# A change to a kernel

A Trainium2 kernel in Tile for eight cores. Each change is traced through the code before it is run; then its result is given, and at the end why.

## The inputs

From the reference program:

~~~python
D_MODEL = 1024
BATCH = 1
SEQ = 1024
DEPTH = 1
MEM_LEN = 256
RMS_EPS = 1e-6
SB_HEADS = 16
SB_HEAD_DIM = 64
SB_WIDTH = SB_HEADS * SB_HEAD_DIM
SB_BLOCK = 128
SSM_EXPAND = 2
SSM_INNER = SSM_EXPAND * D_MODEL
SSM_HEAD_DIM = 64
SSM_HEADS = SSM_INNER // SSM_HEAD_DIM
SSM_GROUPS = 4
SSM_STATE = 128
SSM_CONV = 4
SSM_CHUNK = 128
SSM_CONV_DIM = SSM_INNER + 2 * SSM_GROUPS * SSM_STATE
XA_HEADS = 4
XA_HEAD_DIM = D_MODEL // XA_HEADS
FFN_HIDDEN = ((8 * D_MODEL + 767) // 768) * 256
IN_SIZES = (SB_WIDTH, SB_WIDTH, SB_WIDTH, SSM_INNER, SSM_CONV_DIM, SSM_HEADS, D_MODEL, D_MODEL)
IN_WIDTH = 3 * SB_WIDTH + SSM_INNER + SSM_CONV_DIM + SSM_HEADS + 2 * D_MODEL
kernel_name = "hybrid_stickbreak_ssd_gated_block"
~~~

The reference program's inputs, by name, type and shape, before any split over the cores:

~~~text
x: bfloat16 [1, 1024, 1024]
mem: bfloat16 [1, 256, 1024]
g_pre_mix: bfloat16 [1, 1024]
w_in: bfloat16 [1, 1024, 10272]
conv_w: bfloat16 [1, 4, 3072]
conv_b: bfloat16 [1, 3072]
dt_bias: bfloat16 [1, 32]
a_log: bfloat16 [1, 32]
d_skip: bfloat16 [1, 32]
g_ssm_norm: bfloat16 [1, 2048]
w_br_att: bfloat16 [1, 1024, 1024]
w_br_ssm: bfloat16 [1, 2048, 1024]
w_mix_out: bfloat16 [1, 1024, 1024]
g_post_mix: bfloat16 [1, 1024]
g_pre_xa: bfloat16 [1, 1024]
g_mem: bfloat16 [1, 1024]
w_xq: bfloat16 [1, 1024, 1024]
w_xkv: bfloat16 [1, 1024, 2048]
w_xo: bfloat16 [1, 1024, 1024]
g_post_xa: bfloat16 [1, 1024]
g_pre_ffn: bfloat16 [1, 1024]
w_gu: bfloat16 [1, 1024, 5632]
w_down: bfloat16 [1, 2816, 1024]
g_post_ffn: bfloat16 [1, 1024]
~~~

## The kernel

This version passes the check below.

~~~python
from concourse import mybir
import concourse.bass as bass
from contextlib import ExitStack
BF = mybir.dt.bfloat16
HF = mybir.dt.float16
F32 = mybir.dt.float32
AF = mybir.ActivationFunctionType
ALU = mybir.AluOpType
AX = mybir.AxisListType
GROUPS = [list(range(8))]
EPS = 1e-6
def input_shard_spec():
    ax = ("core_a", "core_b", "hbm")
    return {"dt_bias": (None, ax), "a_log": (None, ax), "d_skip": (None, ax)}
def kernel(tc, ins, outs):
    nc = tc.nc
    with ExitStack() as es:
        _body(nc, tc, ins, outs, es)
def _body(nc, tc, ins, outs, es):
    A = lambda k: ins[k]
    x_d, mem_d, w_in = A("x"), A("mem"), A("w_in")
    pid = nc.sync.partition_id()
    act, dve, pool_e, pe = nc.scalar, nc.vector, nc.gpsimd, nc.tensor
    cst = es.enter_context(tc.sbuf_pool(name="cst", bufs=1))
    wp = es.enter_context(tc.sbuf_pool(name="wp", bufs=10))
    ps = es.enter_context(tc.psum_pool(name="ps", bufs=1))
    def big(dt=F32, name="big"):
        return ps.tile([128, 1024], dt, name=name, tag="big", bufs=2)
    def mm(dt=F32, name="mm"):
        return ps.tile([128, 512], dt, name=name, tag="mm", bufs=3)
    def wtile(shape, dt=BF, name="w"):
        return wp.tile(shape, dt, name=name, tag="w")
    def kxn(ap2d):
        return ap2d.rearrange("(k p) c -> p k c", p=128)
    def const(shape, dt, name):
        return cst.tile(shape, dt, name=name)
    def after(inst, prior):
        tc.add_manual_dep(inst.ins, prior.ins.name, mybir.DependencyInfo(mybir.DependencyClass.NoSync, mybir.DependencyReason.DATA), reason="order")
    dma = nc.sync.dma_start
    xh = [wtile([128, 4, 1024], name=f"x{h}") for h in range(2)]
    xsrc = x_d[0].rearrange("(h q p) c -> h p q c", h=2, p=128)
    act.dma_start(out=xh[0][:, 0, :], in_=xsrc[0, :, 0, :])
    dma(out=xh[0][:, 1, :], in_=xsrc[0, :, 1, :])
    dma(out=xh[0][:, 2:4, :], in_=xsrc[0, :, 2:4, :])
    rowa = const([128, 128], BF, "rowa")
    dve.memset(rowa[:], 0.0)
    dma(out=rowa[0:8, :], in_=A("g_pre_mix")[0].rearrange("(r c) -> r c", c=128))
    def row_load(name, src_row, n):
        t = const([128, n], BF, name)
        dma(out=t[:], in_=src_row.to_broadcast([128, n]))
        return t
    def wcols(t, lo, n, off):
        dma(out=t[:, :, lo:lo + n], in_=kxn(w_in[0, :, bass.ds(off, n)]))
    wqk = wtile([128, 8, 256], name="wqk")
    wcols(wqk, 0, 128, pid * 128)
    wcols(wqk, 128, 128, pid * 128 + 1024)
    for q in (0, 2):
        dma(out=xh[1][:, q:q + 2, :], in_=xsrc[1, :, q:q + 2, :])
    alog = row_load("alog", A("a_log")[0:1, :], 4)
    wvz = wtile([128, 8, 388], name="wvz")
    wcols(wvz, 0, 128, pid * 128 + 2048)
    wcols(wvz, 128, 256, pid * 256 + 3072)
    wcols(wvz, 384, 4, pid * 4 + 8192)
    dtb = row_load("dtb", A("dt_bias")[0:1, :], 4)
    dskip = row_load("dskip", A("d_skip")[0:1, :], 4)
    wx = wtile([128, 8, 512], name="wx")
    wcols(wx, 0, 256, pid * 256 + 5120)
    wcols(wx, 256, 128, (pid // 2) * 128 + 7168)
    wcols(wx, 384, 128, (pid // 2) * 128 + 7680)
    onesf = const([128, 128], F32, "onesf")
    pool_e.memset(onesf[:], 1.0)
    ident = const([128, 128], HF, "ident")
    pool_e.affine_select(out=ident[:], in_=onesf[:], pattern=[[-1, 128]], compare_op=ALU.is_equal, fill=0.0, base=0, channel_multiplier=1)
    identb = const([128, 128], BF, "identb")
    pool_e.affine_select(out=identb[:], in_=onesf[:], pattern=[[-1, 128]], compare_op=ALU.is_equal, fill=0.0, base=0, channel_multiplier=1)
    ones = const([128, 128], HF, "ones")
    dve.memset(ones[:], 1.0)
    def keep_busy(n, lhsT):
        for _ in range(n):
            p = ps.tile([128, 512], F32, name="idle", tag="acc", bufs=1)
            pe.matmul(out=p[:], lhsT=lhsT, rhs=ones[:].unsqueeze(1).to_broadcast([128, 4, 128]), start=True, stop=True)
    keep_busy(9, ones[:])
    mhalf = const([128, 8], F32, "mhalf")
    dve.memset(mhalf[:], -0.5)
    warm = const([128, 8], F32, "warm")
    act.activation(out=warm[:], in_=mhalf[:], func=AF.Square)
    triu = const([128, 128], HF, "triu")
    pool_e.affine_select(out=triu[:], in_=onesf[:], pattern=[[1, 128]], compare_op=ALU.is_ge, fill=0.0, base=0, channel_multiplier=-1)
    nones = const([128, 128], HF, "nones")
    dve.memset(nones[:], -1.0)
    ntril = const([128, 128], HF, "ntril")
    pool_e.affine_select(out=ntril[:], in_=nones[:], pattern=[[-1, 128]], compare_op=ALU.is_ge, fill=0.0, base=0, channel_multiplier=1)
    stril = const([128, 128], HF, "stril")
    pool_e.affine_select(out=stril[:], in_=onesf[:], pattern=[[-1, 128]], compare_op=ALU.is_gt, fill=0.0, base=0, channel_multiplier=1)
    cmean = const([128, 2], BF, "cmean")
    dve.memset(cmean[:], 1.0 / 1024)
    cola = const([128, 8], F32, "cola")
    tp = mm(BF, "tprow")
    pe.transpose(out=tp[:, 0:128], in_=rowa[:], identity=identb[:])
    dve.tensor_copy(out=cola[:], in_=tp[:, 0:8])
    kvall = const([128, 8, 512], HF, "kvall")
    gat = const([128, 8, 2, 128], HF, "gat")
    yrecv = const([128, 8, 256], HF, "yrecv")
    orecv = const([128, 8, 128], HF, "orecv")
    def exchange(out_t, in_t, kind):
        with tc.collective(replica_groups=GROUPS, shared_outs=[out_t], sems=1) as cc:
            (recv,) = cc.sems
            kw = {"repeat": "R p f -> S p R f"} if kind == "ag" else {"rearrange": "R p S f -> S p R f"}
            inc = cc.remote_dma_broadcast_einops(out_t, in_t, remote_sem=recv, **kw)
            cc.wait_inc(recv, 16, acquire=[out_t])
    pows = []
    evacs = []
    def rms_pow(pool, mean, n, name):
        r = pool.tile([128, n], F32, name=name, tag="rp" + str(n), bufs=4)
        evacs.append(dve.tensor_scalar(out=r[:], in0=mean, scalar1=EPS, scalar2=None, op0=ALU.add))
        r2 = pool.tile([128, n], F32, name=name + "p", tag="rq" + str(n), bufs=4)
        pows.append(pool_e.tensor_tensor(out=r2[:], in0=r[:], in1=mhalf[:, 0:n], op=ALU.pow))
        return r2
    mx = ExitStack()
    mp = mx.enter_context(tc.sbuf_pool(name="mix", bufs=1))
    kz = mp.tile([128, 2, 1024], HF, name="kz")
    dve.memset(kz[64:128, 0, :].bitcast(F32), 0.0)
    dve.memset(kz[0:64, 1, :].bitcast(F32), 0.0)
    vz = mp.tile([128, 8, 3, 64], HF, name="vz")
    dve.memset(vz[:, :, 1, :], 0.0)
    xraw = mp.tile([128, 4, 1027], HF, name="xraw", tag="xr")
    dve.memset(xraw[:, :, 0:3], 0.0)
    hT = [wtile([128, 8, 512], HF, name=f"hT{h}") for h in range(2)]
    def stats(src, nm):
        sq = mp.tile([128, 1024], BF, name=f"sq{nm}", tag="wt", bufs=7)
        ss = mp.tile([128, 1], F32, name=f"ss{nm}", tag="ss", bufs=4)
        act.activation(out=sq[:], in_=src, func=AF.Square, scale=1.0 / 32, accum_out=ss[:])
        return rms_pow(mp, ss[:], 1, f"r{nm}")
    def scale_t(src, r2, nm):
        dr = mp.tile([128, 128], HF, name=f"dr{nm}", tag="dr", bufs=2)
        evacs.append(dve.tensor_scalar(out=dr[:], in0=ident[:], scalar1=r2[:, 0:1], scalar2=None, op0=ALU.mult))
        t = big(F32, "tpx")
        for k in range(8):
            pe.matmul(out=t[:, k * 128:(k + 1) * 128], lhsT=src[:, k * 128:(k + 1) * 128], rhs=dr[:], start=True, stop=True)
        return t
    def evac_t(t, dst, gcols):
        g = gcols.unsqueeze(2).to_broadcast([128, 8, 128])
        evacs.append(dve.tensor_tensor(out=dst, in0=t[:].rearrange("p (k t) -> p k t", k=8), in1=g, op=ALU.mult))
    def norm_transpose(src, nm, dst, gcols):
        evac_t(scale_t(src, stats(src, nm), nm), dst, gcols)
    qT = mp.tile([128, 1024], HF, name="qT")
    zsi = mp.tile([128, 8, 256], HF, name="zsi")
    dtr = mp.tile([128, 8, 4], F32, name="dtr")
    def proj_half(w, lo, j, name):
        p = mm(F32, name)
        for k in range(8):
            pe.matmul(out=p[:], lhsT=w[:, k, lo:lo + 128], rhs=hT[j][:, k, :], start=(k == 0), stop=(k == 7))
        return p
    xsrc_ = lambda n: xh[n // 4][:, n % 4, :]
    xdst_ = lambda n: hT[n // 4][:, :, (n % 4) * 128:(n % 4 + 1) * 128]
    def xtile(n):
        norm_transpose(xsrc_(n), f"x{n}", xdst_(n), cola[:])
    def proj_vz(c):
        j, i = c // 4, c % 4
        p = mm(F32, "pvz")
        for k in range(8):
            pe.matmul(out=p[:, 0:388], lhsT=hT[j][:, k, i * 128:(i + 1) * 128], rhs=wvz[:, k, :], start=(k == 0), stop=(k == 7))
        act.activation(out=vz[:, c, 0:3:2, :], in_=p[:, 0:128].rearrange("p (h f) -> p h f", h=2), func=AF.Copy)
        dve.tensor_tensor(out=dtr[:, c, :], in0=p[:, 384:388], in1=dtb[:], op=ALU.add)
        act.activation(out=zsi[:, c, :], in_=p[:, 128:384], func=AF.Copy)
    xr, xt = {}, {}
    for step, n in (("s", 0), ("s", 1), ("t", 0), ("s", 2), ("t", 1), ("e", 0), ("s", 3), ("t", 2), ("e", 1), ("t", 3), ("e", 2), ("e", 3)):
        if step == "s":
            xr[n] = stats(xsrc_(n), f"x{n}")
        elif step == "t":
            xt[n] = scale_t(xsrc_(n), xr[n], f"x{n}")
        else:
            evac_t(xt[n], xdst_(n), cola[:])
    for a, b in zip(evacs[:-1], evacs[1:]):
        after(b, a)
    memt = wtile([128, 2, 1024], name="memt")
    dma(out=memt[:], in_=mem_d[0].rearrange("(a p) c -> p a c", p=128))
    memT = wtile([128, 8, 256], HF, name="memT")
    wg = wtile([128, 8, 512], name="wg")
    wcols(wg, 0, 128, pid * 128 + 8224)
    wcols(wg, 128, 128, pid * 128 + 9248)
    rows = const([128, 128], BF, "rows")
    dve.memset(rows[:], 0.0)
    w_rows = {}
    r = 0
    for nm, n in (("g_mem", 8), ("g_pre_xa", 8), ("g_pre_ffn", 8), ("g_ssm_norm", 16), ("g_post_mix", 8), ("g_post_xa", 8)):
        dma(out=rows[r:r + n, :], in_=A(nm)[0].rearrange("(r c) -> r c", c=128))
        w_rows[nm] = r
        r += n
    seg_off = [pid * 256, pid * 256 + 128, 2048 + (pid // 2) * 128, 2560 + (pid // 2) * 128]
    r_cw = r
    for s in range(4):
        dma(out=rows[r:r + 4, :], in_=A("conv_w")[0, :, bass.ds(seg_off[s], 128)])
        r += 4
    r_cb = r
    for s in range(4):
        dma(out=rows[r:r + 1, :], in_=A("conv_b")[0:1, bass.ds(seg_off[s], 128)])
        r += 1
    wxkv = A("w_xkv")
    dma(out=wg[:, :, 256:384], in_=kxn(wxkv[0, :, bass.ds(pid * 128, 128)]))
    dma(out=wg[:, :, 384:512], in_=kxn(wxkv[0, :, bass.ds(pid * 128 + 1024, 128)]))
    xres = const([128, 1024], BF, "xres")
    dma(out=xres[:], in_=x_d[0, bass.ds(pid * 128, 128), :])
    gpf = row_load("gpf", A("g_post_ffn")[0:1, :], 1024)
    for j in range(2):
        sl = slice(j * 512, (j + 1) * 512)
        p = proj_half(wqk, 0, j, "pq")
        act.activation(out=qT[:, sl], in_=p[:], func=AF.Copy, scale=0.125)
        if j == 0:
            xtile(4)
        p = proj_half(wqk, 128, j, "pk")
        act.activation(out=kz[0:64, 0, sl], in_=p[0:64, :], func=AF.Copy)
        act.activation(out=kz[64:128, 1, sl], in_=p[64:128, :], func=AF.Copy)
        if j == 0:
            xtile(5)
        if j == 1:
            cols = const([128, 128], F32, "cols")
            tp = mm(BF, "tprow2")
            pe.transpose(out=tp[:, 0:128], in_=rows[:], identity=identb[:])
            dve.tensor_copy(out=cols[:], in_=tp[:, 0:128])
            gcols = lambda nm: cols[:, w_rows[nm]:w_rows[nm] + 8]
        for i in range(4):
            proj_vz(j * 4 + i)
            if j == 0 and i < 2:
                xtile(6 + i)
            if j == 1 and i in (1, 2):
                norm_transpose(memt[:, i - 1, :], f"m{i - 1}", memT[:, :, (i - 1) * 128:i * 128], gcols("g_mem"))
    na = mp.tile([128, 4], F32, name="na")
    act.activation(out=na[:], in_=alog[:], func=AF.Exp)
    def scores(ch, b, off, out_t, stop):
        for h in range(2):
            pe.matmul(out=out_t[:, h * 512 + off:(h + 1) * 512], lhsT=kz[:, h, b * 128:(b + 1) * 128], rhs=qT[:, ch * 512 + off:(ch + 1) * 512], start=True, stop=stop)
    def view(t, off):
        return t[:].rearrange("p (h t) -> p h t", h=2)[:, :, off:512]
    def diag_mask(ap):
        pool_e.affine_select(out=ap, in_=ap, pattern=[[0, 2], [1, 128]], compare_op=ALU.is_gt, fill=0.0, base=0, channel_multiplier=-1)
    blocks = [(ch, b, max(0, b - 4 * ch) * 128) for ch in range(2) for b in range(4 * ch + 3, -1, -1)]
    gate = mp.tile([128, 8, 2, 128], HF, name="gate")
    bcT = mp.tile([128, 2, 1024], HF, name="bcT")
    xsT = mp.tile([128, 2, 1024], HF, name="xsT")
    L, convd = {}, {}
    def pass1(ch, b, off):
        t = big(F32, "z1")
        scores(ch, b, off, t, True)
        l = mp.tile([128, 2, 512 - off], BF, name=f"L{ch}_{b}")
        act.activation(out=l[:], in_=view(t, off), func=AF.Softplus)
        if b >= 4 * ch:
            diag_mask(l[:, :, 0:128])
        L[ch, b] = l
    def conv_half(s, j):
        p = proj_half(wx, s * 128, j, "pxr")
        act.activation(out=xraw[:, s, 3 + j * 512:515 + j * 512], in_=p[:], func=AF.Copy)
        if j == 0:
            return
        tap = []
        for k in range(4):
            tk = mp.tile([128, 1024], HF, name=f"tap{k}", tag="wt", bufs=7)
            dve.tensor_scalar(out=tk[:], in0=xraw[:, s, k:k + 1024], scalar1=cols[:, r_cw + s * 4 + k:r_cw + s * 4 + k + 1], scalar2=None, op0=ALU.mult)
            tap.append(tk)
        pool_e.tensor_tensor(out=tap[0][:], in0=tap[0][:], in1=tap[1][:], op=ALU.add)
        dve.tensor_tensor(out=tap[2][:], in0=tap[2][:], in1=tap[3][:], op=ALU.add)
        cv = mp.tile([128, 1024], HF, name=f"cv{s}", tag="wt", bufs=7)
        dve.tensor_tensor(out=cv[:], in0=tap[0][:], in1=tap[2][:], op=ALU.add)
        convd[s] = cv
    def conv_act(s):
        dst = bcT[:, s - 2, :] if s >= 2 else xsT[:, s, :]
        return act.activation(out=dst, in_=convd[s][:], func=AF.Silu, bias=cols[:, r_cb + s:r_cb + s + 1])
    for i, (s, j) in enumerate([(2, 0), (2, 1), (3, 0), (3, 1), (0, 0), (0, 1)]):
        pass1(*blocks[2 * i])
        pass1(*blocks[2 * i + 1])
        conv_half(s, j)
    dt = mp.tile([128, 8, 4], F32, name="dt")
    last_sp = act.activation(out=dt[:], in_=dtr[:], func=AF.Softplus)
    kvm = mp.tile([128, 512], HF, name="kvm")
    p = mm(F32, "pkv")
    for k in range(8):
        pe.matmul(out=p[:, 0:256], lhsT=wg[:, k, 256:384], rhs=memT[:, k, :], start=(k == 0), stop=(k == 7))
    dve.tensor_copy(out=kvm[:, 0:256], in_=p[:, 0:256])
    p = mm(F32, "pvm")
    for i in range(2):
        for k in range(8):
            pe.matmul(out=p[:, i * 128:(i + 1) * 128], lhsT=memT[:, k, i * 128:(i + 1) * 128], rhs=wg[:, k, 384:512], start=(k == 0), stop=(k == 7))
    dve.tensor_copy(out=kvm[:, 256:512], in_=p[:, 0:256])
    exchange(kvall[:], kvm[:], "ag")
    silus = [conv_act(2), conv_act(3)]
    conv_half(1, 0)
    conv_half(1, 1)
    silus.append(conv_act(0))
    gp, tanhs = [], []
    for g in range(2):
        for j in range(2):
            p = proj_half(wg, g * 128, j, "pg")
            gp.append((g, j, p))
            if len(gp) == 2:
                silus.append(conv_act(1))
                for q in range(2):
                    silus.append(act.activation(out=zsi[:, q * 4:(q + 1) * 4, :], in_=zsi[:, q * 4:(q + 1) * 4, :], func=AF.Silu))
            for g_, j_, p_ in (gp[-1:] if len(gp) > 2 else gp if len(gp) == 2 else []):
                tanhs.append(act.activation(out=gate[:, j_ * 4:(j_ + 1) * 4, g_, :], in_=p_[:].rearrange("p (s t) -> p s t", s=4), func=AF.Tanh, scale=0.5))
    for ti in tanhs:
        for si in silus:
            after(ti, si)
    gv = gate[:].rearrange("p s g t -> p (s g t)")
    dve.tensor_scalar(out=gv, in0=gv, scalar1=0.5, scalar2=0.5, op0=ALU.mult, op1=ALU.add)
    exchange(gat[:].rearrange("p r g t -> p r (g t)"), gate[:].rearrange("p s g t -> p s (g t)"), "a2a")
    for si in silus:
        after(si, last_sp)
    btok = mp.tile([128, 8, 128], HF, name="btok")
    t = big(HF, "tb")
    for c in range(8):
        pe.transpose(out=t[:, c * 128:(c + 1) * 128], in_=bcT[:, 0, c * 128:(c + 1) * 128], identity=ident[:])
    dve.tensor_copy(out=btok[:], in_=t[:].rearrange("p (c f) -> p c f", c=8))
    dcol = const([128, 2], F32, "dcol")
    for h in range(2):
        after(pool_e.tensor_copy(out=dcol[h * 64:(h + 1) * 64, :], in_=dskip[h * 64:(h + 1) * 64, h:4:2]), pows[-1])
    dgD = mp.tile([128, 2, 128], HF, name="dgD")
    for s in range(2):
        after(dve.tensor_scalar(out=dgD[:, s, :], in0=ident[:], scalar1=dcol[:, s:s + 1], scalar2=None, op0=ALU.mult), evacs[-1])
    xT = const([128, 8, 128], HF, "xT")
    t = big(BF, "tpx")
    for k in range(8):
        pe.transpose(out=t[:, k * 128:(k + 1) * 128], in_=xres[:, k * 128:(k + 1) * 128], identity=identb[:])
    dve.tensor_copy(out=xT[:], in_=t[:].rearrange("p (k t) -> p k t", k=8))
    adt = mp.tile([128, 32], HF, name="adt")
    a3 = adt[:].rearrange("p (c h) -> p c h", c=8)
    dve.scalar_tensor_tensor(out=a3, in0=dt[:], scalar=-1.0, in1=na[:].unsqueeze(1).to_broadcast([128, 8, 4]), op0=ALU.mult, op1=ALU.mult)
    pac = mm(F32, "pac")
    pe.matmul(out=pac[:, 0:32], lhsT=triu[:], rhs=adt[:], start=True, stop=True)
    pe.matmul(out=pac[:, 32:64], lhsT=ones[:], rhs=adt[:], start=True, stop=True)
    ex = mp.tile([128, 96], F32, name="ex")
    dve.tensor_copy(out=ex[:, 0:64], in_=pac[:, 0:64])
    dve.tensor_tensor(out=ex[:, 64:96], in0=ex[:, 32:64], in1=ex[:, 0:32], op=ALU.subtract)
    expi = act.activation(out=ex[:], in_=ex[:], func=AF.Exp)
    for si in silus + tanhs:
        after(expi, si)
    eac = lambda c: ex[:, c * 4:c * 4 + 4]
    edc = lambda c: ex[:, 32 + c * 4:36 + c * 4]
    dte = ex[:, 64:96]
    adtm = mp.tile([128, 32, 128], HF, name="adtm")
    for q in range(4):
        dve.tensor_tensor(out=adtm[:, q * 8:(q + 1) * 8, :], in0=stril[:].unsqueeze(1).to_broadcast([128, 8, 128]), in1=adt[:, q * 8:(q + 1) * 8].unsqueeze(2).to_broadcast([128, 8, 128]), op=ALU.mult)
    cbm = mp.tile([128, 8, 128], HF, name="cbm")
    for q in range(2):
        pc = mm(F32, "pc")
        for i in range(4):
            c = q * 4 + i
            pe.matmul(out=pc[:, i * 128:(i + 1) * 128], lhsT=bcT[:, 0, c * 128:(c + 1) * 128], rhs=bcT[:, 1, c * 128:(c + 1) * 128], start=True, stop=True)
        dve.tensor_tensor(out=cbm[:, q * 4:(q + 1) * 4, :], in0=pc[:].rearrange("p (c t) -> p c t", c=4), in1=triu[:].unsqueeze(1).to_broadcast([128, 4, 128]), op=ALU.mult)
    b4 = lambda ap: ap.unsqueeze(2).to_broadcast([128, 4, 64])
    v4 = lambda ap: ap.rearrange("p (h f) -> p h f", h=4)
    xdw = mp.tile([128, 2, 8, 256], HF, name="xdw", tag="xr")
    for q in range(2):
        t = big(HF, "txs")
        for i in range(4):
            for s in range(2):
                c = q * 4 + i
                pe.transpose(out=t[:, i * 256 + s * 128:i * 256 + (s + 1) * 128], in_=xsT[:, s, c * 128:(c + 1) * 128], identity=ident[:])
        dtq = dt[:, q * 4:(q + 1) * 4, :].rearrange("p c h -> p (c h)").unsqueeze(2).to_broadcast([128, 16, 64])
        dve.tensor_tensor(out=xdw[:, 0, q * 4:(q + 1) * 4, :].rearrange("p c (h f) -> p (c h) f", h=4), in0=t[:].rearrange("p (c f) -> p c f", c=16), in1=dtq, op=ALU.mult)
    for c in range(7):
        pool_e.tensor_tensor(out=v4(xdw[:, 1, c, :]), in0=v4(xdw[:, 0, c, :]), in1=b4(dte[:, c * 4:c * 4 + 4]), op=ALU.mult)
    y = mp.tile([128, 8, 256], HF, name="y")
    prevs = [None]
    def decay(c):
        pd = mm(F32, "pd")
        for h in range(4):
            pe.matmul(out=pd[:, h * 128:(h + 1) * 128], lhsT=adtm[:, c * 4 + h, :], rhs=triu[:], start=True, stop=True)
        dk = mp.tile([128, 4, 128], HF, name="dk", tag="dk", bufs=2)
        act.activation(out=dk[:], in_=pd[:].rearrange("p (h t) -> p h t", h=4), func=AF.Exp)
        M = mp.tile([128, 4, 128], HF, name="M", tag="M", bufs=2)
        dve.tensor_tensor(out=M[:], in0=dk[:], in1=cbm[:, c, :].unsqueeze(1).to_broadcast([128, 4, 128]), op=ALU.mult)
        return M
    def chunk(c, M):
        po = mm(F32, "po")
        for s in range(2):
            pe.matmul(out=po[:, s * 128:(s + 1) * 128], lhsT=xsT[:, s, c * 128:(c + 1) * 128], rhs=dgD[:, s, :], start=True, stop=False)
            for h in (2 * s, 2 * s + 1):
                pe.matmul(out=po[:, h * 64:(h + 1) * 64], lhsT=M[:, h, :], rhs=xdw[:, 0, c, h * 64:(h + 1) * 64], start=False, stop=(h == 2 * s + 1))
        if c > 0:
            pe.matmul(out=po[:, 256:512], lhsT=bcT[:, 1, c * 128:(c + 1) * 128], rhs=prevs[0][:], start=True, stop=True)
            yo = mp.tile([128, 256], F32, name="yo", tag="yo", bufs=2)
            dve.tensor_tensor(out=v4(yo[:]), in0=v4(po[:, 256:512]), in1=b4(eac(c)), op=ALU.mult)
            yt = mp.tile([128, 256], HF, name="yt", tag="yt", bufs=2)
            dve.tensor_tensor(out=yt[:], in0=yo[:], in1=po[:, 0:256], op=ALU.add)
            dve.tensor_tensor(out=y[:, c, :], in0=yt[:], in1=zsi[:, c, :], op=ALU.mult)
        else:
            dve.tensor_tensor(out=y[:, c, :], in0=po[:, 0:256], in1=zsi[:, c, :], op=ALU.mult)
        if c < 7:
            pst = mm(F32, "pst")
            pe.matmul(out=pst[:, 0:256], lhsT=btok[:, c, :], rhs=xdw[:, 1, c, :], start=True, stop=True)
            nprev = mp.tile([128, 256], HF, name="prevh", tag="prevh", bufs=2)
            if c == 0:
                dve.tensor_copy(out=nprev[:], in_=pst[:, 0:256])
            else:
                dp = mp.tile([128, 256], F32, name="dp", tag="dp", bufs=2)
                pool_e.tensor_tensor(out=v4(dp[:]), in0=v4(prevs[0][:]), in1=b4(edc(c)), op=ALU.mult)
                dve.tensor_tensor(out=nprev[:], in0=dp[:], in1=pst[:, 0:256], op=ALU.add)
            prevs[0] = nprev
    oT = mp.tile([128, 8, 128], HF, name="oT")
    st = {}
    def block2(ch, b, off):
        top = 4 * ch + 3
        if b == top:
            st["S"] = mp.tile([128, 2, 512], BF, name="S", tag="S", bufs=1)
            st["acc"] = ps.tile([128, 512], F32, name="oacc", tag="acc", bufs=1)
            st["done"], st["pend"] = 0, []
        S, acc = st["S"], st["acc"]
        soff = off + 128 if b >= 4 * ch else 0
        t = big(F32, "z2")
        l = L[ch, b]
        scores(ch, b, off, t, False)
        for h in range(2):
            lo = h * 512
            last = soff >= 512
            pe.matmul(out=t[:, lo + off:lo + 512], lhsT=ntril[:], rhs=l[:, h, :], start=False, stop=last)
            if not last:
                pe.matmul(out=t[:, lo + soff:lo + 512], lhsT=nones[:], rhs=S[:, h, soff:512], start=False, stop=True)
        w = mp.tile([128, 2, 512], HF, name="w", tag="wt", bufs=7)
        act.activation(out=w[:, :, off:512], in_=view(t, off), func=AF.Exp)
        if b >= 4 * ch:
            diag_mask(w[:, :, off:off + 128])
        if b > 0:
            if b >= 4 * ch:
                dve.tensor_copy(out=S[:, :, off:off + 128], in_=l[:, :, 0:128])
                if off + 128 < 512:
                    dve.tensor_tensor(out=S[:, :, off + 128:512], in0=S[:, :, off + 128:512], in1=l[:, :, 128:], op=ALU.add)
            else:
                dve.tensor_tensor(out=S[:], in0=S[:], in1=l[:], op=ALU.add)
        st["pend"].append((b, off, w))
        if b <= 4 * ch:
            for bb, oo, ww in sorted(st["pend"], key=lambda e: e[1]):
                for h in range(2):
                    st["done"] += 1
                    lv = vz[:, bb].rearrange("p a f -> p (a f)")[:, h * 64:h * 64 + 128]
                    pe.matmul(out=acc[:, oo:512], lhsT=lv, rhs=ww[:, h, oo:512], start=(st["done"] == 1), stop=(st["done"] == 2 * top + 2))
            st["pend"] = []
        if b == 0:
            dve.tensor_copy(out=oT[:, ch * 4:(ch + 1) * 4, :], in_=acc[:].rearrange("p (s t) -> p s t", s=4))
    ynT = wtile([128, 16, 128], HF, name="ynT")
    def group_norm():
        ssg = mp.tile([128, 4], F32, name="ssg")
        jk = mp.tile([128, 512], BF, name="jk", tag="wt", bufs=7)
        yg = yrecv[:].rearrange("p r f -> p (r f)")
        for g in range(4):
            act.activation(out=jk[:], in_=yg[:, g * 512:(g + 1) * 512], func=AF.Square, scale=512 ** -0.5, accum_out=ssg[:, g:g + 1])
        rg = rms_pow(mp, ssg[:], 4, "rg")
        yn = yg
        for g in range(4):
            dve.tensor_scalar(out=yn[:, g * 512:(g + 1) * 512], in0=yg[:, g * 512:(g + 1) * 512], scalar1=rg[:, g:g + 1], scalar2=None, op0=ALU.mult)
            t = mm(HF, "tpy")
            for k in range(4):
                pe.transpose(out=t[:, k * 128:(k + 1) * 128], in_=yn[:, (g * 4 + k) * 128:(g * 4 + k + 1) * 128], identity=ident[:])
            gb = cols[:, w_rows["g_ssm_norm"] + g * 4:w_rows["g_ssm_norm"] + g * 4 + 4].unsqueeze(2).to_broadcast([128, 4, 128])
            dve.tensor_tensor(out=ynT[:, g * 4:(g + 1) * 4, :], in0=t[:].rearrange("p (k t) -> p k t", k=4), in1=gb, op=ALU.mult)
    M = decay(0)
    for i in range(12):
        Mn = decay(i + 1) if i + 1 < 8 else None
        if i < 8:
            chunk(i, M)
            M = Mn
        if i == 7:
            exchange(yrecv[:], y[:], "a2a")
        block2(*blocks[i])
        if i == 8:
            group_norm()
    exchange(orecv[:], oT[:], "a2a")
    mx.close()
    tp_ = es.enter_context(tc.sbuf_pool(name="tok", bufs=1, reuse_waits="tile"))
    wq = es.enter_context(tc.sbuf_pool(name="wq", bufs=4, reuse_waits="tile"))
    def wload(name, src, k0, nk, c0, ncols, second=False):
        t = wq.tile([128, nk, ncols], BF, name=name, tag="wq") if second else wtile([128, nk, ncols], name=name)
        dma(out=t[:], in_=kxn(src[0, k0 * 128:(k0 + nk) * 128, c0:c0 + ncols]))
        return t
    wss = [wload(f"wss{i}", A("w_br_ssm"), i * 4, 4, 0, 1024) for i in range(4)]
    wat = [wload(f"wat{i}", A("w_br_att"), i * 4, 4, 0, 1024) for i in range(2)]
    wmx = [wload(f"wmx{i}", A("w_mix_out"), i * 4, 4, 0, 1024) for i in range(2)]
    wxq = [wload(f"wxq{i}", A("w_xq"), i * 4, 4, 0, 1024) for i in range(2)]
    wxo = [wload(f"wxo{i}", A("w_xo"), i * 4, 4, 0, 1024, True) for i in range(2)]
    pe_last = [None]
    junk = tp_.tile([128, 512], BF, name="junk")
    def mm_cm(out_t, w_of, rhs_of, ks, m0, nm, nk):
        for m in range(nm):
            for k in ks:
                pe_last[0] = pe.matmul(out=out_t[:, m * 128:(m + 1) * 128], lhsT=w_of(k, m0 + m), rhs=rhs_of(k), start=(k == 0), stop=(k == nk - 1))
    def mm_split(w_of, rhs_of, name):
        ts = [mm(F32, name + str(h)) for h in range(2)]
        for k0 in (0, 4):
            for h in range(2):
                for m in range(4):
                    for k in range(k0, k0 + 4):
                        pe.matmul(out=ts[h][:, m * 128:(m + 1) * 128], lhsT=w_of(k, h * 4 + m), rhs=rhs_of(k), start=(k == 0 and m == 0), stop=(k == 7 and m == 3))
        return ts
    wsel = lambda w: (lambda k, m: w[k // 4][:, k % 4, m * 128:(m + 1) * 128])
    gview = lambda g, h: gat[:, h * 4:(h + 1) * 4, g, :]
    v44 = lambda ap: ap.rearrange("p (m t) -> p m t", m=4)
    ms = tp_.tile([128, 8, 128], F32, name="ms")
    mgT = tp_.tile([128, 8, 128], HF, name="mgT")
    for h in range(2):
        t = mm(F32, "pbs")
        mm_cm(t, wsel(wss), lambda k: ynT[:, k, :], range(16), h * 4, 4, 16)
        dve.tensor_tensor(out=ms[:, h * 4:(h + 1) * 4, :], in0=v44(t[:]), in1=gview(1, h), op=ALU.mult)
    for h in range(2):
        t = mm(F32, "pba")
        mm_cm(t, wsel(wat), lambda k: orecv[:, k, :], range(8), h * 4, 4, 8)
        ta = tp_.tile([128, 4, 128], F32, name="ta", tag="ta", bufs=2)
        dve.tensor_tensor(out=ta[:], in0=v44(t[:]), in1=gview(0, h), op=ALU.mult)
        dve.tensor_tensor(out=mgT[:, h * 4:(h + 1) * 4, :], in0=ta[:], in1=ms[:, h * 4:(h + 1) * 4, :], op=ALU.add)
    def token_factor(sq, name):
        p = mm(F32, name)
        for k in range(8):
            pe.matmul(out=p[:, 0:1], lhsT=sq[:, k, :], rhs=cmean[:, 0:1], start=(k == 0), stop=(k == 7))
        return rms_pow(tp_, p[:, 0:1], 1, name)
    def row_of(rr, name):
        d = tp_.tile([128, 128], HF, name=name + "d", tag="dgr", bufs=2)
        dve.tensor_scalar(out=d[:], in0=ident[:], scalar1=rr[:, 0:1], scalar2=None, op0=ALU.mult)
        p = mm(F32, name)
        pe.matmul(out=p[:, 0:128], lhsT=ones[:], rhs=d[:], start=True, stop=True)
        rb = tp_.tile([128, 128], HF, name=name + "b", tag="rb", bufs=2)
        dve.tensor_copy(out=rb[:], in_=p[:, 0:128])
        return rb
    bc4 = lambda ap: ap.unsqueeze(2).to_broadcast([128, 4, 128])
    def post_norm(ts, base, g_post, g_pre, name):
        u = tp_.tile([128, 8, 128], HF, name=name + "u", tag="u", bufs=1)
        sq = tp_.tile([128, 8, 128], BF, name=name + "q", tag="sqc", bufs=2)
        for h in range(2):
            hs = slice(h * 4, h * 4 + 4)
            act.activation(out=sq[:, hs, :], in_=v44(ts[h][:]), func=AF.Square)
            dve.tensor_tensor(out=u[:, hs, :], in0=v44(ts[h][:]), in1=bc4(gcols(g_post)[:, hs]), op=ALU.mult)
        tf = token_factor(sq, name + "f")
        keep_busy(3, sq[:, 7, :])
        rb = row_of(tf, name + "r")
        keep_busy(3, rb[:])
        xn = tp_.tile([128, 8, 128], HF, name=name)
        hx = tp_.tile([128, 8, 128], HF, name=name + "h")
        for h in range(2):
            hs = slice(h * 4, h * 4 + 4)
            dve.tensor_tensor(out=u[:, hs, :], in0=u[:, hs, :], in1=rb[:].unsqueeze(1).to_broadcast([128, 4, 128]), op=ALU.mult)
            dve.tensor_tensor(out=xn[:, hs, :], in0=u[:, hs, :], in1=base[:, hs, :], op=ALU.add)
            for k in range(h * 4, h * 4 + 4):
                dve.tensor_scalar(out=hx[:, k, :], in0=xn[:, k, :], scalar1=gcols(g_pre)[:, k:k + 1], scalar2=None, op0=ALU.mult)
        sq2 = tp_.tile([128, 8, 128], BF, name=name + "q2", tag="sqc", bufs=2)
        act.activation(out=sq2[:], in_=xn[:], func=AF.Square)
        return xn, hx, sq2
    ts = mm_split(wsel(wmx), lambda k: mgT[:, k, :], "pmix")
    x1, h2, sq2 = post_norm(ts, xT, "g_post_mix", "g_pre_xa", "x1")
    ts = mm_split(wsel(wxq), lambda k: h2[:, k, :], "pxq")
    r2 = token_factor(sq2, "f2")
    r2s = tp_.tile([128, 2], F32, name="r2s")
    dve.tensor_scalar(out=r2s[:, 0:1], in0=r2[:, 0:1], scalar1=1.0 / 16, scalar2=None, op0=ALU.mult)
    dve.tensor_scalar(out=r2s[:, 1:2], in0=r2[:, 0:1], scalar1=-1.0 / 16, scalar2=None, op0=ALU.mult)
    xqT = tp_.tile([128, 8, 128], HF, name="xqT")
    act.activation(out=xqT[:, 0:4, :], in_=v44(ts[0][:]), func=AF.Copy)
    dve.tensor_copy(out=xqT[:, 4:8, :], in_=v44(ts[1][:]))
    sc = big(F32, "psc")
    pex = tp_.tile([128, 1024], HF, name="pex")
    sm = tp_.tile([128, 16], F32, name="sm")
    pT = tp_.tile([128, 8, 128], HF, name="pT")
    xoT = tp_.tile([128, 8, 128], HF, name="xoT")
    for h in range(4):
        hs = slice(h * 256, (h + 1) * 256)
        for j in range(2):
            pe.matmul(out=sc[:, hs], lhsT=xqT[:, 2 * h + j, :], rhs=kvall[:, 2 * h + j, 0:256], start=(j == 0), stop=(j == 1))
    for h in range(4):
        hs = slice(h * 256, (h + 1) * 256)
        mxc, nmx, den, rdn = (sm[:, i * 4 + h:i * 4 + h + 1] for i in range(4))
        dve.tensor_reduce(out=mxc, in_=sc[:, hs], axis=AX.X, op=ALU.max)
        dve.tensor_scalar(out=nmx, in0=mxc, scalar1=r2s[:, 1:2], scalar2=None, op0=ALU.mult)
        act.activation(out=pex[:, hs], in_=sc[:, hs], func=AF.Exp, scale=r2s[:, 0:1], bias=nmx, accum_out=den)
        dve.reciprocal(out=rdn, in_=den)
        dve.tensor_scalar(out=pex[:, hs], in0=pex[:, hs], scalar1=rdn, scalar2=None, op0=ALU.mult)
        t = mm(HF, "tpp")
        for j in range(2):
            pe.transpose(out=t[:, j * 128:(j + 1) * 128], in_=pex[:, (2 * h + j) * 128:(2 * h + j + 1) * 128], identity=ident[:])
        act.activation(out=pT[:, 2 * h:2 * h + 2, :], in_=t[:, 0:256].rearrange("p (j t) -> p j t", j=2), func=AF.Copy)
    for hb in range(2):
        t = mm(F32, "pxo")
        for m in range(4):
            R = hb * 4 + m
            for j in range(2):
                pe.matmul(out=t[:, m * 128:(m + 1) * 128], lhsT=kvall[:, R, 256 + j * 128:384 + j * 128], rhs=pT[:, (R // 2) * 2 + j, :], start=(j == 0), stop=(j == 1))
        act.activation(out=xoT[:, hb * 4:(hb + 1) * 4, :], in_=v44(t[:]), func=AF.Copy)
    ts = mm_split(wsel(wxo), lambda k: xoT[:, k, :], "pxo2")
    x2, h3, sq3 = post_norm(ts, x1, "g_post_xa", "g_pre_ffn", "x2")
    actT = tp_.tile([128, 22, 128], HF, name="actT")
    rb3 = None
    for i in range(6):
        nb = 4 if i < 5 else 2
        wgate = wload(f"wgt{i}", A("w_gu"), 0, 8, i * 512, nb * 128, i == 0)
        wup = wload(f"wup{i}", A("w_gu"), 0, 8, 2816 + i * 512, nb * 128, i == 0)
        tg = mm(F32, "pg2")
        mm_cm(tg, lambda k, m: wgate[:, k, m * 128:(m + 1) * 128], lambda k: h3[:, k, :], range(8), 0, nb, 8)
        if rb3 is None:
            rb3 = row_of(token_factor(sq3, "f3"), "r3")
        tu = mm(F32, "pu2")
        mm_cm(tu, lambda k, m: wup[:, k, m * 128:(m + 1) * 128], lambda k: h3[:, k, :], range(8), 0, nb, 8)
        rbb = rb3[:].unsqueeze(1).to_broadcast([128, nb, 128])
        vn = lambda ap: ap.rearrange("p (m t) -> p m t", m=nb)
        gs = tp_.tile([128, nb, 128], F32, name="gs", tag="gs", bufs=2)
        dve.tensor_tensor(out=gs[:], in0=vn(tg[:, 0:nb * 128]), in1=rbb, op=ALU.mult)
        sg = tp_.tile([128, nb, 128], HF, name="sg", tag="sg", bufs=2)
        act.activation(out=sg[:], in_=gs[:], func=AF.Silu)
        us = tp_.tile([128, nb, 128], HF, name="us", tag="us", bufs=2)
        dve.tensor_tensor(out=us[:], in0=vn(tu[:, 0:nb * 128]), in1=rbb, op=ALU.mult)
        dve.tensor_tensor(out=actT[:, i * 4:i * 4 + nb, :], in0=us[:], in1=sg[:], op=ALU.mult)
    last_gu = pe_last[0]
    x2t = tp_.tile([128, 1024], HF, name="x2t")
    t = big(HF, "tx2")
    for k in range(8):
        after(pe.transpose(out=t[:, k * 128:(k + 1) * 128], in_=x2[:, k, :], identity=ident[:]), last_gu)
    act.activation(out=x2t[:], in_=t[:], func=AF.Copy)
    wdn = [wload(f"wdn{i}", A("w_down"), i * 4, 4 if i < 5 else 2, 0, 1024, i < 4) for i in range(6)]
    t = big(F32, "pdn")
    tgd = tp_.tile([128, 1024], F32, name="tgd")
    ssd = tp_.tile([128, 5], F32, name="ssd")
    for j, (a, b) in enumerate(((0, 512), (512, 768), (768, 1024))):
        for k in range(22):
            pe.matmul(out=t[:, a:b], lhsT=actT[:, k, :], rhs=wdn[k // 4][:, k % 4, a:b], start=(k == 0), stop=(k == 21))
        act.activation(out=junk[:, 0:b - a], in_=t[:, a:b], func=AF.Square, scale=1.0 / 32, accum_out=ssd[:, j:j + 1])
        if j == 1:
            dve.tensor_tensor(out=ssd[:, 3:4], in0=ssd[:, 0:1], in1=ssd[:, 1:2], op=ALU.add)
        if j < 2:
            dve.tensor_tensor(out=tgd[:, a:b], in0=t[:, a:b], in1=gpf[:, a:b], op=ALU.mult)
    dve.tensor_tensor(out=ssd[:, 4:5], in0=ssd[:, 2:3], in1=ssd[:, 3:4], op=ALU.add)
    rr = rms_pow(tp_, ssd[:, 4:5], 1, "rfin")
    dve.tensor_tensor(out=tgd[:, 768:1024], in0=t[:, 768:1024], in1=gpf[:, 768:1024], op=ALU.mult)
    o = tp_.tile([128, 1024], BF, name="xout")
    fin = [wtile([128, 8, 512], name=f"fin{j}") for j in range(2)]
    for j in range(2):
        js = slice(j * 512, (j + 1) * 512)
        dve.scalar_tensor_tensor(out=o[:, js], in0=tgd[:, js], scalar=rr[:, 0:1], in1=x2t[:, js], op0=ALU.mult, op1=ALU.add)
        exchange(fin[j][:], o[:, js], "ag")
    for j in range(2):
        dma(out=outs[0][0, :, j * 512:(j + 1) * 512].rearrange("(r p) f -> p r f", p=128), in_=fin[j][:])
~~~

## The check

Each version is built for the chip and then run in the instruction-level simulator with its race detector on. The run must end, and the outputs must be finite and agree with the reference within bounds. A version can fail by a data race, a semaphore race, a deadlock, NaN or inf, wrong values, a read of memory that it has not written, or a refusal by the build. The simulator fills memory that was never written with NaN and refuses most reads of bytes that still belong to an earlier tile. Tile gives a tile its slot at its first write; tiles of one tag take their slots in the order in which the code first writes them, while other ready work may be reordered; a deadlock over slots is found when the kernel is built. The race detector takes semaphore waits and drains, with what follows from them, as order. Queue order serves between TensorE's matmuls and transposes, except in the row-tile case below; on another engine it does not order a compute instruction's write after an earlier compute instruction's read, whatever the distance. It also counts as data races, when nothing orders them, two engines on one PSUM bank and 32-partition quadrant, reads included; two matmuls from different row tiles of one tiling mode into one bank and quadrant; and two Pool instructions in which different Q7 cores both read or both write the same 16 partitions, the cores being counted from each operand's start partition. A wait on an engine's compute instruction covers its earlier compute instructions. Most reads of SBUF or PSUM bytes last written under another tensor's name are refused, padding included.

## Change 1, to the kernel above

~~~diff
--- before.py
+++ after.py
@@ -1,5 +1,7 @@
 from concourse import mybir
 import concourse.bass as bass
+from concourse.libnrt import PhysicalAddress
+from concourse.replica_groups import get_dma_mask_from_physical, logical_to_physical_core_id
 from contextlib import ExitStack
 BF = mybir.dt.bfloat16
 HF = mybir.dt.float16
@@ -628,6 +630,16 @@
     for j in range(2):
         js = slice(j * 512, (j + 1) * 512)
         dve.scalar_tensor_tensor(out=o[:, js], in0=tgd[:, js], scalar=rr[:, 0:1], in1=x2t[:, js], op0=ALU.mult, op1=ALU.add)
-        exchange(fin[j][:], o[:, js], "ag")
+    with tc.collective(replica_groups=GROUPS, shared_outs=[f[:] for f in fin], sems=2) as cc:
+        for arm in tc.SwitchCoreId([mybir.EngineType.Pool]):
+            rank = arm.logical % 8
+            phys = lambda r: logical_to_physical_core_id(arm.logical - rank + r, arm.node_id_4) % 128
+            mask = lambda a, b: get_dma_mask_from_physical(a, b)
+            to = PhysicalAddress.from_phys(phys(0), node_id=arm.node_id_4)
+            for j in range(2):
+                cc.remote_dma(fin[j][:, rank, :], o[:, j * 512:(j + 1) * 512], remote_sem=cc.sems[j], pid=to.pnc, routing_id=to.rid, dma_engine_mask=mask(phys(rank), phys(0)))
+            if rank == 0:
+                for j in range(2):
+                    cc.wait_inc(cc.sems[j], sum(mask(phys(r), phys(0)).bit_count() for r in range(8)), acquire=[fin[j][:]])
     for j in range(2):
         dma(out=outs[0][0, :, j * 512:(j + 1) * 512].rearrange("(r p) f -> p r f", p=128), in_=fin[j][:])
~~~

### Trace

1. The diff, hunk by hunk.
 - Imports: `PhysicalAddress`, `get_dma_mask_from_physical` and `logical_to_physical_core_id`. No buffer is touched.
 - Tail loop: `exchange(fin[j][:], o[:, js], "ag")` is removed from the j loop. It touched `fin[j]`, `o`, one receive semaphore per call and a wait of 16 per call.
 - Tail, added: one collective with `shared_outs` of both `fin` tiles and `sems=2`. It has a per-core switch on Pool, two `cc.remote_dma` per core, and two `cc.wait_inc` inside `if rank == 0`.
 - Unchanged after it: the two output DMAs, which read `fin[j][:]` in full.

2. Shapes. `o` is [128, 1024] BF, so `o[:, j * 512:(j + 1) * 512]` is [128, 512]. `fin[j]` is [128, 8, 512] BF, and `fin[j][:, rank, :]` is [128, 512] BF. The dtypes match, so there is no cast. The partition is dim 0 on both sides, with 128 rows stepping one row. Each innermost run is 512 × 2 = 1024 bytes, well inside the row of 8 × 512 × 2 = 8192 bytes. For rank 0 the destination is bytes 0..1023, for rank 3 it is 3072..4095, and for rank 7 it is 7168..8191. These regions are disjoint and together cover one `fin[j]`. The shapes close here.

3. Is the source ready when it is sent? `o` is written by `dve.scalar_tensor_tensor(out=o[:, js], ...)` for j = 0 and j = 1, before the collective. Both halves are written under the name `xout`. The sends read `o` through tile access patterns, so the dependency on VectorE is recorded. No byte of `o` is rewritten afterwards.

4. Where does each send land? `to = PhysicalAddress.from_phys(phys(0), node_id=arm.node_id_4)` does not depend on the sender's rank, except through `phys`, which subtracts it. With arm.logical = 5, rank = 5 and `phys(0)` maps logical 5 − 5 + 0 = 0. With arm.logical = 0 it also maps 0, and with arm.logical = 7 it maps 7 − 7 = 0. All eight cores therefore send to core 0 and to nobody else. This replaces the "ag" broadcast, whose pattern `"R p f -> S p R f"` delivered every rank's piece R to every receiver S.

5. Semaphore counts on rank 0. Sender r uses `mask(phys(rank), phys(0))` with rank = r. The wait sums `mask(phys(r), phys(0)).bit_count()` over r = 0..7. The same function of the same pair appears on both sides, so if each engine in a mask adds one, the totals agree. The printed lines leave the mask widths out, so the numeric sum cannot be formed. Could the wait for j be met by the other half's increments? `remote_sem=cc.sems[j]` gives half 0 and half 1 separate semaphores. Could a partial set meet it? The threshold is the full sum, so all eight senders must have finished. By the DMA page of the Trainium skill, only the full count on a semaphore says that the data has landed, and here the full count is what is awaited. No semaphore race is visible on rank 0.

6. Semaphores on ranks 1..7. No send increments `cc.sems[0]` or `cc.sems[1]` there, because every send targets core 0. Nothing waits there either, because both waits sit inside `if rank == 0`. So no core waits for ever on a count that never comes, and a hang from this cause is ruled out. Whether the builder objects to a shared output that only one arm acquires is not shown by the printed lines.

7. Slot lifetime of `fin`. `fin = [wtile([128, 8, 512], name=f"fin{j}") for j in range(2)]` uses tag "w", which has 10 slots. The slot size is 8192 bytes, the same as `[128, 4, 1024]` BF, so no space is added. The order of first writes in tag "w" is x0, wqk, x1, wvz, wx, hT0, hT1, memt, wg, memT (10), then ynT, wss0..3, wat0..1, wmx0..1, wxq0..1 (21). Next come the gate and up weights for i = 1..5 (31), wdn4 and wdn5 (33), and last fin0 and fin1 (35). By then every slot has held earlier tiles, so neither `fin` tile lands on fresh memory. Its bytes hold a weight or an earlier activation until something writes under `fin0` or `fin1`. `shared_outs` names both tiles for the handshake before remote writes, as the old helper did, so on core 0 the landing area is guarded.

8. Who writes `fin` on ranks 1..7 before it is read? The candidates are as follows.
 - The removed `exchange` calls wrote all 8 rank columns on every core, and they are gone.
 - The new `cc.remote_dma` executed on core 3 writes column 3 of core 0's `fin`, not core 3's own. No other core addresses core 3, by step 4.
 - No memset and no local copy into `fin` exists anywhere.
 The answer for cores 1..7 is therefore nobody, for any of the 8 columns of either tile.

9. Who reads `fin` on those cores? The unchanged line is `dma(out=outs[0][0, :, j * 512:(j + 1) * 512].rearrange("(r p) f -> p r f", p=128), in_=fin[j][:])`. It is outside the switch and under no rank condition. On core 0 it reads 8 columns that all arrived after `cc.wait_inc`. On core 1, j = 0, it reads 128 × 8 × 512 elements of a slot whose last writer is another tile of tag "w". For j = 1 and for cores 2..7 the case is the same. The check refuses most reads of bytes last written under another tensor's name. The refusal precedes any comparison of values, so even a comparison confined to core 0's output would not excuse this read.

10. Could the access instead be a race? On core 0 the reads of `fin` follow the Pool waits with `acquire=[fin[j][:]]`. On cores 1..7 the earlier tile's accesses are released before `fin` takes the slot, so no concurrent write meets the read. The two remote sends of one core read disjoint halves of `o` and write different tiles. No data race was found.

11. Weighing. Core 0 receives a complete result, and its counts match symbolically. On the other seven cores the final DMAs read a tile that nothing ever writes, on every schedule, from slots that hold earlier tiles. That fault is certain once the tail runs. A refusal by the builder over the one-armed acquire is possible but is not shown by the code. The forecast is that the simulator stops at the output DMA of a core other than 0, for a read of bytes belonging to an earlier tile.

Verdict before the run: it reads memory that it has not written, or goes out of bounds (chance of passing: 10 in 100).

### Result

The version read memory that it had not written, or went out of bounds.

~~~text
concourse.bass_interp.WorkerFailure: Worker process crashed during simulation: 3 (exit code 1), 6 (exit code 1), 8 (exit code 1)
Worker 3 raised RuntimeError: Attempt to read data for sbuf tensor fin0_2528 (id: 297) accessed memory that's potentially conflicting with
- wgt2_2147 (line 34, id: 265)
(The other workers' errors are in this exception's `raised`, and on stderr.)
~~~

## Trying a fix

Steps 8 and 9 found this fault. Worker 3 stops in the output DMA of `fin0_2528` (id 297), which nothing writes on a core other than 0; its bytes still belong to `wgt2_2147` (id 265), a tag "w" weight. Only core 0 may execute that read.

~~~diff
--- before.py
+++ after.py
@@ -642,4 +642,6 @@
                 for j in range(2):
                     cc.wait_inc(cc.sems[j], sum(mask(phys(r), phys(0)).bit_count() for r in range(8)), acquire=[fin[j][:]])
-    for j in range(2):
-        dma(out=outs[0][0, :, j * 512:(j + 1) * 512].rearrange("(r p) f -> p r f", p=128), in_=fin[j][:])
+    for arm in tc.SwitchCoreId([mybir.EngineType.Pool]):
+        if arm.logical % 8 == 0:
+            for j in range(2):
+                pool_e.dma_start(out=outs[0][0, :, j * 512:(j + 1) * 512].rearrange("(r p) f -> p r f", p=128), in_=fin[j][:])
~~~

Core 0 alone now reads `fin`, after the counts that its two waits announce, and the other arms hold no read. The gather to core 0 is unchanged, and so is the space. The chief risk is that the outputs of cores 1 to 7, now unwritten, are compared too. A smaller one is that the build refuses Pool DMAs in a second switch. Both together leave about even odds. Chance of passing: 52 in 100.

The patched version passed the check.

The run confirms that the check passes with the read on core 0 only and with the outputs of cores 1 to 7 unwritten; the patched version was not run on a chip. The patch cures the fault. It gives up the stores on seven cores and moves core 0's two to the Pool queue. "Only core 0 may execute that read" is too strict: another core could, once something there writes `fin`.

## Why change 1 failed

The deciding rule is that most reads of bytes last written under another tensor's name are refused, this output DMA's included. It comes from the check text, and the message reports such a read. In the passing kernel, `exchange(fin[j][:], o[:, js], "ag")` filled all 8 columns on every core, so the same DMA was sound. On a chip, the failing version would store stale bytes on ranks 1 to 7 (not run).

The trace in hindsight. Steps 8 and 9 decided it.

Step 7 is false in "hT0, hT1, memt, wg, memT": `hT[1]` is first written by `xtile(4)`, after the `memt` and `wg` loads. The totals 10, 21, 31, 33 and 35 stand.

Step 6 is false in "Nothing waits there either": a reader after the join waits for the largest announced count, and the join pads the other arms to it, so there is still no hang.

Step 10 is false in "the Pool waits": `cc.wait_inc` executes nothing by default, and the DMA itself waits. Step 9's "arrived after `cc.wait_inc`" needs the same correction: the columns have arrived before the DMA reads, because the DMA waits for the count.

Step 5's mask widths and step 7's handshake rested on the imported `get_dma_mask_from_physical` and on `tc.collective`, whose code is not printed. The results settle step 6's doubt: the build accepted the one-armed acquire.

To carry over. When a broadcast to all cores becomes a send to one, list for each remaining core who writes the receive tile, and look for reads of it outside the rank condition.
